# A change to a kernel

A Trainium2 kernel in raw Bass for eight cores. Each change is traced through the code before it is run; then its result is given, and at the end why.

## The inputs

From the reference program:

~~~python
D_MODEL = 1024
BATCH = 8
SEQ = 2048
DEPTH = 1
DEC_BATCH = 128
DEC_SEQ = 1
PAST_LEN = 16384
PAGE_SIZE = 128
D_A = D_MODEL
G_A = 8
D_B = D_MODEL
G_B = 8
DG_B = D_B // G_B
CHUNK = 128
CONV_W = 3
D_FF = 2816
P_DIM = 256
N_IN = 3 * D_A + 2 * D_B + 2 * D_MODEL
EPS = 1e-6
kernel_name = "hybrid_shortconv_gmlp_convffn_step"
def setup_inputs(seed: int = 0) -> dict:
    key = jax.random.key(seed)
    ks = jax.random.split(key, 24)
    f32 = jnp.float32
    def nrm(k, shape, scale):
        return jax.random.normal(k, shape, f32) * scale
    def gain(k, shape):
        return 1.0 + 0.05 * jax.random.normal(k, shape, f32)
    return {
        "x_prompt": nrm(ks[0], (BATCH, SEQ, D_MODEL), 1.0),
        "x_sample": nrm(ks[1], (DEC_BATCH, DEC_SEQ, D_MODEL), 1.0),
        "p_prompt": nrm(ks[2], (DEPTH, BATCH, SEQ, P_DIM), 1.0),
        "p_sample": nrm(ks[3], (DEPTH, DEC_BATCH, DEC_SEQ, P_DIM), 1.0),
        "state_conv_a": nrm(ks[4], (DEPTH, DEC_BATCH, CONV_W - 1, D_A), 1.0),
        "state_conv_ffn": nrm(ks[5], (DEPTH, DEC_BATCH, CONV_W - 1, 2 * D_FF), 1.0),
        "g_mix": gain(ks[6], (DEPTH, D_MODEL)),
        "w_in": nrm(ks[7], (DEPTH, D_MODEL, N_IN), D_MODEL ** -0.5),
        "w_conv_a": nrm(ks[8], (DEPTH, CONV_W, D_A), CONV_W ** -0.5),
        "w_out_a": nrm(ks[9], (DEPTH, D_A, D_MODEL), D_A ** -0.5),
        "g_v": gain(ks[10], (DEPTH, D_B)),
        "w_spatial": nrm(ks[11], (DEPTH, G_B, CHUNK, CHUNK), CHUNK ** -0.5),
        "b_spatial": 1.0 + 0.05 * jax.random.normal(ks[12], (DEPTH, G_B, CHUNK), f32),
        "w_out_b": nrm(ks[13], (DEPTH, D_B, D_MODEL), D_B ** -0.5),
        "w_o": nrm(ks[14], (DEPTH, D_MODEL, D_MODEL), 0.5 * D_MODEL ** -0.5),
        "g_ffn": gain(ks[15], (DEPTH, D_MODEL)),
        "w_up": nrm(ks[16], (DEPTH, D_MODEL, 2 * D_FF), D_MODEL ** -0.5),
        "w_conv_ffn": nrm(ks[17], (DEPTH, CONV_W, 2 * D_FF), CONV_W ** -0.5),
        "w_down": nrm(ks[18], (DEPTH, D_FF, D_MODEL), 0.5 * D_FF ** -0.5),
        "g_ple": gain(ks[19], (DEPTH, D_MODEL)),
        "w_ple_gate": nrm(ks[20], (DEPTH, D_MODEL, D_MODEL), D_MODEL ** -0.5),
        "w_ple": nrm(ks[21], (DEPTH, P_DIM, D_MODEL), P_DIM ** -0.5),
        "g_final": gain(ks[22], (D_MODEL,)),
    }
~~~

## The kernel

This version passes the check below. Parts that the changes do not touch are left out, as marked.

~~~python
import contextlib
import itertools
import numpy as np
import concourse.bass as bass
import concourse.mybir as mybir
from concourse.bass_utils import run_bass_kernel_spmd
F32 = mybir.dt.float32
BF16 = mybir.dt.bfloat16
AF = mybir.ActivationFunctionType
ALU = mybir.AluOpType
D = 1024
SEQ = 2048
NS = 16
DFF = 2816
NIN = 7168
PD = 256
EPS = 1e-6
NCORES = 8
TT = 1040
WB = 1044
NCST = 128 + 56 + 132 + 8
def slab_items():
# ... lines 23 to 44 left out
ITEMS = slab_items()
ITEM_W = {"w256": 256, "w512": 512, "ple": 1024}
ITEM_OFF = list(itertools.accumulate([128 * nk * ITEM_W[kind] for kind, _, _, nk, _ in ITEMS], initial=0))
NWPK = ITEM_OFF[-1]
class Prog:
    ENGS = ("pe", "act", "dve", "pool", "sp")
    def __init__(self):
        self.ops = {e: [] for e in self.ENGS}
        self.ticket = {e: 0 for e in self.ENGS}
        self.pending = {e: False for e in self.ENGS}
        self.last_write = {}
        self.readers = {}
        self.known = {e: {} for e in self.ENGS}
        self.dma_count = {}
# ... lines 59 to 73 left out
        waits = []
# ... lines 75 to 83 left out
    def _register(self, tok, reads, writes):
        for r in reads:
            d = self.readers.setdefault(r, {})
            if d.get(tok[0], 0) < tok[1]:
                d[tok[0]] = tok[1]
        for w in writes:
            self.last_write[w] = tok
            self.readers[w] = {}
    @staticmethod
    def _flat(seq):
        out = []
        for x in seq:
            if isinstance(x, list):
                out.extend(x)
            else:
                out.append(x)
        return out
    def op(self, eng, fn, reads=(), writes=(), signal=True):
        reads = self._flat(reads); writes = self._flat(writes)
        waits = self._deps(eng, reads, writes)
        if signal:
            self.ticket[eng] += 1
            tok = (eng, self.ticket[eng])
            self.pending[eng] = False
        else:
            tok = (eng, self.ticket[eng] + 1)
            self.pending[eng] = True
        self.ops[eng].append((fn, waits, ("eng", eng) if signal else None))
        self._register(tok, reads, writes)
        return tok
    def dma(self, eng, fn, sem, reads=(), writes=(), tok_override=None):
        reads = self._flat(reads); writes = self._flat(writes)
        waits = self._deps(eng, reads, writes)
        self.dma_count[sem] = self.dma_count.get(sem, 0) + 1
        tok = tok_override or (sem, 16 * self.dma_count[sem])
        self.ops[eng].append((fn, waits, ("dma", sem)))
        self._register(tok, reads, writes)
        return tok
    def final_wait(self, eng, toks):
        deps = {}
        for k, v in toks:
            deps[k] = max(deps.get(k, 0), v)
        self.ops[eng].append((None, list(deps.items()), None))
    def sem_names(self):
        names = set(self.ENGS)
        names.update(self.dma_count.keys())
        return sorted(names)
    def emit(self, block, sems):
        engmap = {"pe": block.tensor, "act": block.scalar, "dve": block.vector,
                  "pool": block.gpsimd, "sp": block.sync}
        for e in self.ENGS:
            ops = self.ops[e]
# ... lines 136 to 138 left out
            def body(engine, ops=ops):
                for fn, waits, sig in ops:
                    for k, v in waits:
                        engine.wait_ge(sems[k], v)
                    if fn is None:
                        continue
                    ins = fn(engine)
                    if sig is not None:
                        if sig[0] == "eng":
                            ins.then_inc(sems[sig[1]], 1)
                        else:
                            ins.then_inc(sems[sig[1]], 16)
            engmap[e](body)
class Rot:
    def __init__(self, items):
        self.items = items
        self.i = 0
        self.held = set()
    def get(self, hold=False):
        while True:
            q = self.i % len(self.items)
            self.i += 1
            if q not in self.held:
                break
        if hold:
            self.held.add(q)
        return self.items[q]
    def free(self, res):
        self.held = {q for q in self.held if self.items[q][1] != res}
def bc_mid(ap, reps):
    p = [list(x) for x in ap.ap]
    return bass.AP(ap.tensor, ap.offset, [p[0], [0, reps], p[1]])
def bc_last(ap, reps):
    p = [list(x) for x in ap.ap]
    return bass.AP(ap.tensor, ap.offset, [p[0], p[1], [0, reps]])
def build_program():
    nc = bass.Bass("TRN2", target_bir_lowering=False)
    P = Prog()
    def din(name, shape):
        return nc.dram_tensor(name, list(shape), F32, kind="ExternalInput").ap()
    def dout(name, shape):
        return nc.dram_tensor(name, list(shape), F32, kind="ExternalOutput").ap()
# ... lines 181 to 192 left out
    with es:
        def sb(name, shape, dt):
            return es.enter_context(nc.sbuf_tensor("s_" + name, list(shape), dt))
# ... lines 196 to 209 left out
        cst = sb("cst", [128, NCST], F32)
        idf = cst[:, 0:128]; cols1 = cst[:, 128:184]; wcfT = cst[:, 184:316]; w00 = cst[:, 316:324]
        idb = sb("idb", [128, 128], BF16)
        ones = sb("ones", [128, 128], BF16)
        WsT = sb("WsT", [128, 8, 128], BF16)
        Ds = sb("Ds", [16, 8, 16], BF16)
        bbcw = sb("bbcw", [128, 1024], F32)
        bbc = bbcw[:, :].rearrange("p (j t) -> p j t", j=8)
# ... lines 218 to 233 left out
        PS = es.enter_context(nc.psum_tensor("pq", [128, 4096], F32))
        wideR = Rot([(wides[i], [("wd", i, 0), ("wd", i, 1)]) for i in range(8)])
        xnbR = Rot([(xnbs[i], ("xnb", i)) for i in range(6)])
        class PsRot:
            def __init__(self):
                self.i = 0
                self.held = set()
            def get(self, n=1, hold=False):
                for d in range(16):
                    s = (self.i + d) % 8
                    if s + n <= 8 and not any(b in self.held for b in range(s, s + n)):
                        break
                else:
                    raise RuntimeError("no psum banks")
                self.i = (s + n) % 8
                if hold:
                    self.held.update(range(s, s + n))
                return PS[:, s * 512:(s + n) * 512], [("ps", b) for b in range(s, s + n)]
            def free(self, res):
                for r in res:
                    self.held.discard(r[1])
            def at(self, s, n=1):
                return PS[:, s * 512:(s + n) * 512], [("ps", b) for b in range(s, s + n)]
        psR = PsRot()
        tp_ctr = [0]
        def tp_bank():
            tp_ctr[0] += 1
            return psR.at(6 + tp_ctr[0] % 2)
        stat_ctr = [0]
        def stat():
            i = stat_ctr[0]
            stat_ctr[0] += 1
            assert i < 96
            return i
        def gcols(gi):
            return cols1[:, gi * 8:gi * 8 + 8]
        def wca(tap, j):
            return cols1[:, 32 + tap * 8 + j: 32 + tap * 8 + j + 1]
        def wcf(tap, c):
            return wcfT[:, tap * 44 + c: tap * 44 + c + 1]
        def MM(out, lhsT, rhs, start, stop, reads, writes, signal):
            P.op("pe", lambda e: e.matmul(out, lhsT=lhsT, rhs=rhs, start=start, stop=stop),
                 reads=reads, writes=writes, signal=signal)
        def TP(out, in_, ident, reads, writes, signal):
            P.op("pe", lambda e: e.transpose(out=out, in_=in_, identity=ident), reads=reads, writes=writes, signal=signal)
        def ACTV(out, in_, func, reads, writes, **kw):
            P.op("act", lambda e: e.activation(out=out, in_=in_, func=func, **kw), reads=reads, writes=writes)
        def ACP(out, in_, reads, writes):
            P.op("act", lambda e: e.copy(out=out, in_=in_), reads=reads, writes=writes)
        def TTT(eng, out, in0, in1, op, reads, writes):
            P.op(eng, lambda e: e.tensor_tensor(out=out, in0=in0, in1=in1, op=op), reads=reads, writes=writes)
        def STT(out, in0, scalar, in1, op0, op1, reads, writes):
            P.op("dve", lambda e: e.scalar_tensor_tensor(out=out, in0=in0, scalar=scalar, in1=in1, op0=op0, op1=op1),
                 reads=reads, writes=writes)
        def CPY(eng, out, in_, reads, writes):
            P.op(eng, lambda e: e.tensor_copy(out=out, in_=in_), reads=reads, writes=writes)
        outs_tok = []
        def store(dst, src, sem, src_res):
            outs_tok.append(P.dma("sp", (lambda e: e.dma_start(out=dst, in_=src)), sem, reads=[src_res]))
        def sem_of(res):
            return "st%d" % res[0][1]
        all_items = ITEMS + ITEMS
        NIT = len(all_items)
        class Ring:
            def __init__(self):
                self.next_load = 0
                self.limit = 1
                self.slot_ptr = 0
                self.occupant = [None] * 8
                self.released = set()
                self.item_slot = {}
            def _try_load(self):
                i = self.next_load
                if i >= NIT or i >= self.limit:
                    return False
                kind, w, k0, nk, c0 = all_items[i]
                ns = 2 if kind == "w512" else 1
                s = self.slot_ptr
                if ns == 2 and s % 2 == 1:
                    s = (s + 1) % 8
                for q in range(ns):
                    occ = self.occupant[(s + q) % 8]
                    if occ is not None and occ not in self.released:
                        return False
                width = ITEM_W[kind]
                flat = ring[:, s:s + ns, :].rearrange("p a b -> p (a b)")
                land = flat[:, 0:nk * width]
                dst = land.rearrange("p (k n) -> p k n", k=nk)
                o = ITEM_OFF[i % len(ITEMS)]
                wsrc = wpk_d[o:o + 128 * nk * width].rearrange("(p l) -> p l", p=128)
                res = [("ring", (s + q) % 8) for q in range(ns)]
                P.dma("pool", (lambda e: e.dma_start(out=land, in_=wsrc)), f"wr{s}", writes=res)
                for q in range(ns):
                    self.occupant[(s + q) % 8] = i
                self.item_slot[i] = (dst, res)
                self.slot_ptr = (s + ns) % 8
                self.next_load += 1
                return True
            def prefetch(self):
                while self._try_load():
                    pass
            def release(self, i):
                self.released.add(i)
                self.prefetch()
        R = Ring()
        item_ctr = [0]
        def next_item():
            i = item_ctr[0]
            item_ctr[0] += 1
            R.prefetch()
            assert i in R.item_slot, (i, R.next_load)
            dst, res = R.item_slot[i]
            return i, dst, res
        def load(dst, src, sem, writes, eng="sp", reads=()):
            P.dma(eng, (lambda e: e.dma_start(out=dst, in_=src)), sem, reads=reads, writes=writes)
        def load_h(pss, t, after=()):
            r0 = pss * 1024 + t * 128
            P.dma("sp", (lambda e: e.dma_start(out=h[:, t, :], in_=x_d[r0:r0 + 128, :])), f"xh{t}", reads=after, writes=[("h", t)])
        def load_xst(t):
            r0 = 1024 + t * 128
            P.dma("sp", (lambda e: e.dma_start(out=xst[t], in_=x_d[r0:r0 + 128, :])), f"xq{t}",
                  reads=["R1busy"], writes=[("xst", t)])
        load(cst[:, :], cst_d[:, :], "ldcst", ["cst"], eng="act")
        load_h(0, 0)
        load_h(0, 1)
        P.op("pool", lambda e: e.memset(mhalf[:], -0.5), writes=["mhalf"])
        P.op("pool", lambda e: e.memset(epsc[:, 0:1], EPS), writes=["epsc"])
        P.op("pool", lambda e: e.memset(epsc[:, 1:2], 4.0 * EPS), writes=["epsc"])
        R.prefetch()
        v0r = R.item_slot[0][1]
        for t, after in ((2, [("h", 0)]), (3, v0r), (4, [("h", 1)] + v0r), (5, [("h", 2)]), (6, [("h", 3)]), (7, [("h", 4)])):
            load_h(0, t, after)
        P.op("pool", lambda e: e.memset(ones[:], 1.0 / 1024.0), writes=["ones"])
        P.op("pool", lambda e: e.memset(carry_a[:], 0.0), writes=[("carry_a", j) for j in range(8)])
        ACTV(st_r[:, 95:96], mhalf[:, 0:1], AF.Gelu_apprx_tanh, ["mhalf"], [("rr", 95)])
        CPY("dve", idb[:], idf, ["cst"], ["idb"])
        def load_gain(g):
            load(gbc[:], g.partition_broadcast(128), "ldg", ["gbc"])
        def setup_loads():
            rd = [("vn", 7)]
            load(gbc[:], g_v.partition_broadcast(128), "ldg", ["gbc"], reads=rd)
            stg = [wideR.get(hold=True) for _ in range(2)]
            load(stg[0][0][:, 0:1024], w_spatial[:, :], "ldws", [stg[0][1]])
            load(stg[1][0][:, 0:128], tri_d[:, :], "ldtri", [stg[1][1]])
            load(bbcw[:, :], b_spatial.rearrange("j t -> (j t)").partition_broadcast(128), "ldbb", ["bbc"])
            load(saT[:].rearrange("p s r j -> p (s r j)"), sa_d[:, :], "ldsa", ["saT"])
            load(sfT[:].rearrange("p s r c -> p (s r c)"), sf_d[:, :], "ldsf", ["sfT"])
            load(hs[:].rearrange("p k s -> p (k s)"), xs_d[:, :], "ldxs", ["hs"])
            load(gfbc[:], g_final.partition_broadcast(128), "ldgf", ["gfbc"])
            return stg
        def setup_spatial(stg):
            (ws, wsr), (tr, trr) = stg
            TTT("dve", WsT[:], ws[:, 0:1024].rearrange("p (j t) -> p j t", j=8), bc_mid(tr[:, 0:128], 8), ALU.mult, [wsr, trr], ["WsT"])
            for j in range(8):
                P.op("dve", lambda e, j=j: e.tensor_scalar_mul(out=Ds[:, j, :], in0=idf[0:16, 0:16], scalar1=w00[0:16, j:j + 1]),
                     reads=["cst"], writes=["Ds"])
            wideR.free(wsr)
            wideR.free(trr)
        def sumsq(src, reads, junk, junk_res, rows, scale=1.0 / 32.0):
            si = stat()
            ACTV(junk, src, AF.Square, reads, [junk_res, ("ss", si)], scale=scale, accum_out=st_ss[0:rows, si:si + 1])
            return si
        def rstd_col(si, rows, e4=0):
            ss = st_ss[0:rows, si:si + 1]
            TTT("pool", ss, ss, epsc[0:rows, e4:e4 + 1], ALU.add, [("ss", si), "epsc"], [("ss", si)])
            TTT("pool", st_r[0:rows, si:si + 1], ss, mhalf[0:rows, 0:1], ALU.pow, [("ss", si), "mhalf"], [("rr", si)])
        class TileNorm:
            def __init__(self, src, src_res, rows, col0, tile, gi, dma=True, junk=None, eng="dve"):
                self.src, self.src_res, self.rows, self.col0, self.tile, self.gi = src, src_res, rows, col0, tile, gi
                self.dma, self.junk, self.eng = dma, junk, eng
                self.xb = None
            def take(self):
                if self.xb is None:
                    self.xb, self.xbr = xnbR.get(hold=True)
            def sq(self):
                if self.junk is None:
                    self.take()
                    junk, jres = self.xb, self.xbr
                else:
                    junk, jres = self.junk
                self.si = sumsq(self.src, [self.src_res], junk[0:self.rows, 0:D], jres, self.rows)
                rstd_col(self.si, self.rows, 1 if self.gi else 0)
            def scale(self):
                self.take()
                out, r = self.xb[0:self.rows, :], st_r[0:self.rows, self.si:self.si + 1]
                rd = [self.src_res, ("rr", self.si)]
                if self.dma:
                    STT(out, self.src, r, gbc[0:self.rows, :], ALU.mult, ALU.mult, rd + ["gbc"], [self.xbr])
                    dst = xn[:, :, self.col0:self.col0 + self.rows]
                    P.dma("sp", lambda e: e.dma_start_transpose(out=dst, in_=out), f"tr{self.tile}", reads=[self.xbr], writes=[("xn", self.tile)])
                    xnbR.free(self.xbr)
                elif self.eng == "act":
                    ACTV(out, self.src, AF.Identity, rd, [self.xbr], scale=r)
                else:
                    P.op("dve", lambda e: e.tensor_scalar_mul(out=out, in0=self.src, scalar1=r), reads=rd, writes=[self.xbr])
            def tp(self, bank=None):
                pz, pzr = bank if bank is not None else tp_bank()
                pzb = pz.bitcast(BF16)
                r = self.rows
                for k in range(8):
                    TP(pzb[:, k * r:(k + 1) * r], self.xb[0:r, k * 128:(k + 1) * 128], idb[0:r, 0:r], [self.xbr, "idb"], pzr, k == 7)
                TTT("dve", xn[:, :, self.col0:self.col0 + r], pzb[:, 0:8 * r].rearrange("p (k t) -> p k t", k=8),
                    bc_last(gcols(self.gi), r), ALU.mult, pzr + ["cst"], [("xn", self.tile)])
                xnbR.free(self.xbr)
        class Pipe:
            def __init__(self):
                self.q = []
                self.unscaled = []
            def push(self, tn):
                tn.sq()
                self.scale()
                self.unscaled.append(tn)
                if not tn.dma:
                    self.q.append(tn)
            def scale(self):
                while self.unscaled:
                    self.unscaled.pop(0).scale()
            def pop_tp(self, bank=None):
                self.q.pop(0).tp(bank)
        def xtiles(c0, n):
            return [("xn", t) for t in range(c0 // 128, (c0 + n - 1) // 128 + 1)]
        def proj(pt, ptr, wv, wres, u, src, src_res, c0, n):
            for k in range(8):
                MM(pt[:, 0:n], wv[:, k, u * 128:(u + 1) * 128], src[:, k, c0:c0 + n], k == 0, k == 7, wres + src_res, ptr, k == 7)
        def sample_sq():
            sq, sqr = xnbR.get()
            sq3 = sq[:, 0:8 * NS].rearrange("p (k s) -> p k s", k=8)
            ACTV(sq3, hs[:, :, :], AF.Square, ["hs"], [sqr])
            return sq3, sqr
        def sample_norm(gi, out, sqp, bank):
            sq3, sqr = sqp
            pz, pzr = bank
            for k in range(8):
                MM(pz[:, 0:NS], ones[:], sq3[:, k, :], k == 0, k == 7, [sqr, "ones"], pzr, k == 7)
            P.op("dve", lambda e: e.tensor_scalar_add(out=rsS[:, 0, :], in0=pz[:, 0:NS], scalar1=4.0 * EPS if gi else EPS), reads=pzr, writes=["rsS0"])
            TTT("pool", rsS[:, 1, :], rsS[:, 0, :], mhalf[:, :], ALU.pow, ["rsS0", "mhalf"], ["rsS1"])
            wd, wdr = wideR.get(hold=True)
            t3 = wd[:, 0:8 * NS].rearrange("p (k s) -> p k s", k=8)
            def finish():
                TTT("dve", t3, hs[:, :, :], bc_mid(rsS[:, 1, :], 8), ALU.mult, ["hs", "rsS1"], [wdr])
                dst, dst_res = (t3, [wdr]) if out is None else out
                TTT("dve", dst, t3, bc_last(gcols(gi), NS), ALU.mult, [wdr, "cst"], dst_res)
                wideR.free(wdr)
                return wd, wdr
            return finish
        pipeA = Pipe()
        def A_push(pss, t):
            if pss == 0:
                pipeA.push(TileNorm(h[:, t, :], ("h", t), 128, t * 128, t, 0, dma=False))
            else:
                pipeA.push(TileNorm(xst[t], ("xst", t), 128, t * 128, t, 0, dma=False, eng="act"))
        vit = {}
        v_si = {}
        b_ctr = [0]
        def B_mm(pss, half, t):
            if half not in vit:
                vit[half] = next_item()
            _, wv, wres = vit[half]
            rows = NS if t == 8 else 128
            pz, pzr = psR.at(b_ctr[0] % 6)
            b_ctr[0] += 1
            for k in range(8):
                MM(pz[0:rows, :], xn[:, k, t * 128:t * 128 + rows], wv[:, k, :], k == 0, k == 7, wres + [("xn", t)], pzr, k == 7)
            ACTV(vn3[0:rows, t, half * 512:(half + 1) * 512], pz[0:rows, :], AF.Gelu_apprx_tanh, pzr, [("vn", t)])
            if half == 1:
                jk, jkr = xnbR.get()
                v_si[t] = sumsq(vn3[0:rows, t, :], [("vn", t)], jk[0:rows, :], jkr, rows)
                rstd_col(v_si[t], rows)
        def V_norm(pss, t):
            rows = NS if t == 8 else 128
            si = v_si[t]
            if pss == 1 and t >= 7:
                ob, obr = wideR.get()
                STT(ob[0:rows, 0:D], vn3[0:rows, t, :], st_r[0:rows, si:si + 1], gbc[0:rows, :], ALU.mult, ALU.mult,
                    [("vn", t), ("rr", si), "gbc"], [obr])
                store(cv_d[:, :] if t == 7 else cvs_d[:, :], ob[0:rows, 0:D], sem_of(obr), obr)
            STT(vn3[0:rows, t, :], vn3[0:rows, t, :], st_r[0:rows, si:si + 1], gbc[0:rows, :], ALU.mult, ALU.mult,
                [("vn", t), ("rr", si), "gbc"], [("vn", t)])
        heads = []
        for t in range(8):
            jk, jkr = wideR.get()
            heads.append(TileNorm(h[:, t, :], ("h", t), 128, t * 128, t, 0, dma=False, junk=(jk[:, 0:512].bitcast(BF16), jkr)))
            heads[t].sq()
            if t == 5:
                R.limit = 2
                R.prefetch()
        R.limit = NIT
        R.prefetch()
        heads[0].scale()
        heads[1].scale()
        heads[0].tp()
        heads[1].tp()
        heads[2].scale()
        for t in range(8):
            B_mm(0, 0, t)
            if t + 3 < 8:
                heads[t + 3].scale()
            if t + 2 < 8:
                heads[t + 2].tp()
        stg = setup_loads()
        for t in range(8):
            B_mm(0, 1, t)
        for half in range(2):
            R.release(vit.pop(half)[0])
        for pss in range(2):
            samp = pss == 1
            if samp:
                blocks = [(0, 347), (347, 347), (694, 346)]
            else:
                blocks = [(0, 512), (512, 512)]
            NB = len(blocks)
            ntile = 9 if samp else 8
            vjobs = [8] * (ntile - 8) + list(range(8))
            for jp in range(4):
                ix, wx, wxr = next_item()
                ic, wc, wcr = next_item()
                ib, wb, wbr = next_item()
                for u in range(2):
                    j = jp * 2 + u
                    tx, txr = wideR.get(); cx, cxr = wideR.get()
                    if pss == 0:
                        P.op("pool", lambda e, cx=cx: e.memset(cx[:, 0:2], 0.0), writes=[cxr])
                    else:
                        CPY("pool", cx[:, 0:2], carry_a[:, :, j], [("carry_a", j)], [cxr])
                    for bi, (c0, n) in enumerate(blocks):
                        pX, pXr = psR.get()
                        proj(pX, pXr, wx, wxr, u, xn, xtiles(c0, n), c0, n)
                        ACP(tx[:, c0:c0 + n], pX[:, 0:n], pXr, [txr])
                    for bi, (c0, n) in enumerate(blocks):
                        pC, pCr = psR.get()
                        proj(pC, pCr, wc, wcr, u, xn, xtiles(c0, n), c0, n)
                        TTT("dve", cx[:, 2 + c0:2 + c0 + n], pC[:, 0:n], tx[:, c0:c0 + n], ALU.mult, pCr + [txr], [cxr])
                    CPY("pool", carry_a[:, :, j], cx[:, 1024:1026], [cxr], [("carry_a", j)])
                    ACTV(tx[:, 0:1024], cx[:, 0:1024], AF.Identity, [cxr, "cst"], [txr], scale=wca(0, j))
                    STT(tx[:, 0:1024], cx[:, 1:1025], wca(1, j), tx[:, 0:1024], ALU.mult, ALU.add, [cxr, txr, "cst"], [txr])
                    STT(tx[:, 0:1024], cx[:, 2:1026], wca(2, j), tx[:, 0:1024], ALU.mult, ALU.add, [cxr, txr, "cst"], [txr])
                    if samp:
                        STT(tx[:, 1024:1040], cx[:, 1026:1042], wca(2, j), sacca[:, j, :], ALU.mult, ALU.add,
                            [cxr, "sacca", "cst"], [txr])
                        CPY("pool", saT[:, :, 1, j], cx[:, 1026:1042], [cxr, "saT"], [("saTo", j)])
                    for bi, (c0, n) in enumerate(blocks):
                        pB, pBr = psR.get()
                        proj(pB, pBr, wb, wbr, u, xn, xtiles(c0, n), c0, n)
                        TTT("dve", ab[:, j, c0:c0 + n], pB[:, 0:n], tx[:, c0:c0 + n], ALU.mult, pBr + [txr], [("ab", j, bi)])
                    for _ in range(2 if j >= 1 else 0):
                        if vjobs:
                            V_norm(pss, vjobs.pop(0))
                            if not vjobs:
                                load_gain(g_ffn)
                    if pss == 0 and j == 4:
                        setup_spatial(stg)
                R.release(ix); R.release(ic); R.release(ib)
            for jp in range(4):
                iu, wu, wur = next_item()
                for u in range(2):
                    j = jp * 2 + u
                    tu, tur = wideR.get(); ts_, tsr = wideR.get()
                    for bi, (c0, n) in enumerate(blocks):
                        pU, pUr = psR.get()
                        proj(pU, pUr, wu, wur, u, xn, xtiles(c0, n), c0, n)
                        ACTV(tu[:, c0:c0 + n], pU[:, 0:n], AF.Gelu_apprx_tanh, pUr, [tur])
                    pS, pSr = psR.get(2)
                    for t in range(8):
                        MM(pS[:, t * 128:(t + 1) * 128], vn3[:, t, j * 128:(j + 1) * 128], WsT[:, j, :], True, True,
                           [("vn", t), "WsT"], [pSr[t // 4]], t % 4 == 3)
                    TTT("dve", ts_[:, 0:1024].rearrange("p (a t) -> p a t", a=8), pS.rearrange("p (a t) -> p a t", a=8),
                        bc_mid(bbc[:, j, :], 8), ALU.add, pSr + ["bbc"], [tsr])
                    TTT("dve", us[:, j, 0:1024], ts_[:, 0:1024], tu[:, 0:1024], ALU.mult, [tsr, tur], [("us", j)])
                    if samp:
                        pq, pqr = psR.get()
                        MM(pq[:, 0:NS], vn3[0:NS, 8, j * 128:(j + 1) * 128], Ds[:, j, :], True, True, [("vn", 8), "Ds"], pqr, True)
                        STT(us[:, j, 1024:1040], pq[:, 0:NS], bbc[:, j, 0:1], tu[:, 1024:1040], ALU.add, ALU.mult,
                            pqr + [tur, "bbc"], [("us", j)])
                R.release(iu)
            if pss == 0:
                def wv(o, n):
                    return bc_last(o, n)
                sv = [saT[:, :, r, :].rearrange("p s j -> p j s") for r in range(2)]
# ... lines 612 to 621 left out
                TTT("dve", saccf[:], saccf[:], t23, ALU.add, ["saccf", t2r], ["saccf"])
                CPY("pool", saT[:, :, 0, :], saT[:, :, 1, :], ["saT", "sacca"], ["saT"])
                CPY("pool", sfT[:, :, 0, :], sfT[:, :, 1, :], ["sfT", "saccf"], ["sfT"])
            else:
                store(ca_d[:, :], carry_a[:].rearrange("p r j -> p (r j)"), "stca", [("carry_a", j) for j in range(8)])
                store(cas_d[:, :], saT[:].rearrange("p s r j -> p (s r j)"), "stcas", ["saT"] + [("saTo", j) for j in range(8)])
            P.dma("pool", (lambda e, pss=pss: e.dma_start(out=pT[:, :, 0:1024], in_=p_d[:, :, pss * 1024:(pss + 1) * 1024])),
                  "pl", writes=[("pT", 0)])
            if samp:
                P.dma("pool", (lambda e: e.dma_start(out=pT[:, :, 1024:1040], in_=ps_d[:, :, :])), "pls", writes=[("pT", 2)])
            for ip in range(4):
                iga, wga, wgar = next_item()
# ... lines 634 to 636 left out
                for u in range(2):
                    i = ip * 2 + u
                    for bi, (c0, n) in enumerate(blocks):
                        pGA, pGAr = psR.get(); pGB, pGBr = psR.get(); pYA, pYAr = psR.get(); pYB, pYBr = psR.get()
                        proj(pGA, pGAr, wga, wgar, u, xn, xtiles(c0, n), c0, n)
                        proj(pGB, pGBr, wgb, wgbr, u, xn, xtiles(c0, n), c0, n)
# ... lines 643 to 650 left out
                        STT(tB[:, 0:n], tB[:, 0:n], 1.0, pYB[:, 0:n], ALU.add, ALU.mult, [rb] + pYBr, [rb])
                        TTT("pool", m3[:, i, c0:c0 + n], tA[:, 0:n], tB[:, 0:n], ALU.add, [ra, rb], [("m", i, bi)])
                for it in (iga, igb, ioa, iob):
                    R.release(it)
# ... lines 655 to 658 left out
            for t in range(8):
                mres = [("m", k, bi) for bi, (c0, n) in enumerate(blocks) if c0 < (t + 1) * 128 and c0 + n > t * 128 for k in range(8)]
                pO, pOr = psR.at(2 * (t % 3), 2)
                for half in range(2):
                    _, wv_, wvr = wo[half]
                    for k in range(8):
                        MM(pO[:, half * 512:(half + 1) * 512], m3[:, k, t * 128:(t + 1) * 128], wv_[:, k, :], k == 0, k == 7,
                           wvr + mres, [pOr[half]], k == 7)
                if samp and t == 1:
                    pOs, pOsr = psR.at(7)
                    for i in range(8):
                        _, wv_, wvr = wo[i // 4]
                        for k in range(8):
                            MM(pOs[:, i * NS:(i + 1) * NS], wv_[:, k, (i % 4) * 128:(i % 4 + 1) * 128], m3[:, k, 1024:1040], k == 0, k == 7,
                               wvr + [("m", k2, NB - 1) for k2 in range(8)], pOsr, k == 7)
                STT(h[:, t, :], h[:, t, :], 2.0, pO, ALU.mult, ALU.add, pOr + [("h", t)], [("h", t)])
                pipe.push(TileNorm(h[:, t, :], ("h", t), 128, t * 128, t, 1, dma=t < 6))
                if t == 6:
                    load_gain(g_ple)
# ... lines 678 to 680 left out
                if samp and t == 3:
                    s_fin = sample_norm(1, (xn[:, :, 1024:1040], [("xn", 8)]), sqp, psR.at(7))
                if samp and t == 4:
                    s_fin()
# ... lines 685 to 696 left out
            def up_mm(pp, ppr, wv_, wvr, u, q):
                proj(pp[:, q * 512:(q + 1) * 512], [ppr[q]], wv_, wvr, u, xn, xtiles(q * 512, 512), q * 512, 512)
            def up_conv(pp, ppr, cc):
                acc, accr = wideR.get()
                a = acc[:, 0:1024]
                ACTV(a, pp, AF.Identity, ppr + ["cst"], [accr], scale=wcf(2, cc))
                ACP(carry_f[:, :, cc], pp[:, 1022:1024], ppr + (["corr"] if pss == 1 else []), [("carry_f", cc)])
                STT(a[:, 1:1024], pp[:, 0:1023], wcf(1, cc), a[:, 1:1024], ALU.mult, ALU.add,
                    ppr + [accr, "cst", ("carry_f", cc)], [accr])
                STT(a[:, 2:1024], pp[:, 0:1022], wcf(0, cc), a[:, 2:1024], ALU.mult, ALU.add, ppr + [accr, "cst"], [accr])
                if pss == 1:
                    TTT("dve", a[:, 0:2], a[:, 0:2], corr[:, cc, :], ALU.add, [accr, "corr"], [accr])
                return a, accr
            def up_gate(c, fa, fb):
                def run():
                    ACTV(fa[0], fa[0], AF.Gelu_apprx_tanh, [fa[1]], [fa[1]])
                    TTT("pool", act[:, c, 0:1024], fa[0], fb[0], ALU.mult, [fa[1], fb[1]], [("act", c)])
                return run
            def up_sample(c, wa, war, wb, wbr, u):
                pz, pzr = psR.at(6)
                proj(pz, pzr, wa, war, u, xn, [("xn", 8)], 1024, NS)
                proj(pz[:, NS:2 * NS], pzr, wb, wbr, u, xn, [("xn", 8)], 1024, NS)
                o = sfT[:, 0, 1, c:c + 1]
                dst = bass.AP(o.tensor, o.offset, [[NS * 2 * 44, 128], [22, 2], [88, NS]])
                ACP(dst, pz[:, 0:2 * NS].rearrange("p (a s) -> p a s", a=2), pzr + ["sfT"], [("sfTo", c), ("sfTo", c + 22)])
            npair = 3 if samp else 4
            pair_ctr = [0]
            def new_pair():
                q = pair_ctr[0] % npair
                pair_ctr[0] += 1
                return psR.at(2 * q, 2)
            for cp in range(11):
                ia, wa, war = next_item()
# ... lines 730 to 742 left out
                for o in order:
                    if o == "T6":
                        pipe.pop_tp(psR.at(6 if samp else 7))
                    elif o == "T7":
                        pipe.pop_tp(psR.at(7 if samp else 5))
                    elif o in ("S0", "S1"):
                        u = int(o[1])
# ... lines 750 to 785 left out
            for half in range(2):
                its = [next_item() for _ in range(3)]
                hc = slice(half * 512, (half + 1) * 512)
                for grp in range(2):
                    bk = [psR.at(grp * 4 + q) for q in range(4)]
                    if samp and grp == 1:
                        pHs, pHsr = psR.at(2)
                    for q in range(3):
                        _, wv_, wvr = its[q]
                        lo, hi = q * 8, min(22, q * 8 + 8)
                        for tt in range(4):
                            t = grp * 4 + tt
                            pp, ppr = bk[tt]
                            for c in range(lo, hi):
                                MM(pp, act[:, c, t * 128:(t + 1) * 128], wv_[:, c - lo, :], c == 0, c == 21,
                                   wvr + [("act", c)], ppr + (["R1busy"] if c == 21 else []), c == hi - 1)
                            if q == 2:
# ... lines 803 to 805 left out
                        if samp and grp == 1:
                            for i in range(4):
                                for c in range(lo, hi):
                                    MM(pHs[:, i * NS:(i + 1) * NS], wv_[:, c - lo, i * 128:(i + 1) * 128], act[:, c, 1024:1040],
                                       i == 0 and c == 0, i == 3 and c == 21, wvr + [("act", "s")],
                                       pHsr + (["R1busy"] if c == 21 else []), c == hi - 1)
# ... lines 812 to 814 left out
                        if pss == 0 and half == 0:
                            if (grp, q) == (0, 2):
                                sqp = sample_sq()
                            if (grp, q) == (1, 0):
                                s_fin = sample_norm(0, (xn[:, :, 1024:1040], [("xn", 8)]), sqp, psR.at(0))
                            if (grp, q) == (1, 1):
                                s_fin()
# ... lines 822 to 833 left out
            def y_sq(rec):
                t, tg, tgr = rec
                jk, jkr = xnbR.get()
                si = sumsq(tg[:, 0:D], [tgr], jk[:, :], jkr, 128)
                rstd_col(si, 128, 1)
                return (t, tg, tgr, si)
            def y_out(rec):
                t, tg, tgr, si = rec
                STT(tg[:, 0:D], tg[:, 0:D], st_r[:, si:si + 1], gfbc[:, :], ALU.mult, ALU.mult, [tgr, ("rr", si), "gfbc"], [tgr])
                store(y_d[pss * 1024 + t * 128:pss * 1024 + (t + 1) * 128, :], tg[:, 0:D], sem_of(tgr), tgr)
            def sample_I(i0, i1):
                for i in range(i0, i1):
                    for k in range(8):
                        MM(pIs[:, i * NS:(i + 1) * NS], wg[i // 4][1][:, k, (i % 4) * 128:(i % 4 + 1) * 128], xn[:, k, 1024:1040], k == 0, k == 7,
                           wg[i // 4][2] + [("xn", 8)], pIsr, k == 7)
                    for k in range(2):
                        MM(pIs[:, 128 + i * NS:128 + (i + 1) * NS], wpl[:, k, i * 128:(i + 1) * 128], pT[:, k, 1024:1040], k == 0, k == 1,
                           wplr + [("pT", 2)], pIsr, k == 1)
            def sample_tail():
                tg, tgr = wideR.get()
                ACTV(tg[:, 0:128], pIs[:, 0:128], AF.Tanh, pIsr, [tgr], scale=0.5)
                STT(tg[:, 0:128], tg[:, 0:128], 1.0, pIs[:, 128:256], ALU.add, ALU.mult, [tgr] + pIsr, [tgr])
                TTT("dve", hsf, tg[:, 0:128], hsf, ALU.add, [tgr, "hs"], ["hs"])
                return sample_sq()
            def y_last(tg, tgr, pG, pGr, pE, pEr, t):
# ... lines 859 to 866 left out
                for half in range(2):
# ... lines 868 to 871 left out
                    more, mres = (epsc[:, 1:2], "epsc") if half == 0 else (st_ss[:, si[0]:si[0] + 1], ("ss", si[0]))
                    TTT("pool", ss, ss, more, ALU.add, [("ss", si[half]), mres], [("ss", si[half])])
                TTT("pool", st_r[:, si[1]:si[1] + 1], st_ss[:, si[1]:si[1] + 1], mhalf[:, 0:1], ALU.pow,
                    [("ss", si[1]), "mhalf"], [("rr", si[1])])
                yield
# ... lines 877 to 881 left out
            def pair():
                pr[0] += 1
                return psR.at(2 * ((pr[0] - 1) % 3), 2)
            plus = []
            normed = []
            for t in range(8):
                tr = slice(t * 128, (t + 1) * 128)
                pG, pGr = pair()
                pE, pEr = pair()
# ... lines 891 to 893 left out
                for op, half in ((0, 0), (1, 0), (0, 1), (1, 1)) if last else ((0, 0), (0, 1), (1, 0), (1, 1)):
                    if op == 0:
                        _, wv_, wvr = wg[half]
                        for k in range(8):
                            MM(pG[:, half * 512:(half + 1) * 512], xn[:, k, tr], wv_[:, k, :], k == 0, k == 7, wvr + [("xn", t)], [pGr[half]], k == 7)
                    else:
                        for k in range(2):
                            MM(pE[:, half * 512:(half + 1) * 512], pT[:, k, tr], wpl[:, k, half * 512:(half + 1) * 512], k == 0, k == 1,
                               wplr + [("pT", 0)], [pEr[half]], k == 1)
                if last:
# ... lines 904 to 917 left out
                STT(tg[:, 0:D], tg[:, 0:D], 1.0, pE, ALU.add, ALU.mult, [tgr] + pEr, [tgr])
                TTT("dve" if samp and t >= 4 else "pool", tg[:, 0:D], tg[:, 0:D], h[:, t, :], ALU.add, [tgr, ("h", t)], [tgr])
                plus.append((t, tg, tgr))
                while len(normed) > (0 if samp and t >= 5 else 1):
# ... lines 922 to 925 left out
                if pss == 0 and t > 0:
                    A_push(1, t - 1)
                    if len(pipeA.q) > 2:
                        pipeA.pop_tp(psR.at(7) if t < 5 else None)
                if samp:
                    if t == 0:
                        s_fin = sample_norm(2, (xn[:, :, 1024:1040], [("xn", 8)]), sqp, psR.at(7))
                    if t == 1:
                        s_fin()
                    if t in (2, 3):
                        pIs, pIsr = psR.at(7)
                        sample_I((t - 2) * 4, (t - 2) * 4 + 4)
                    if t == 3:
                        sqp = sample_tail()
                    if t == 4:
                        s_fin = sample_norm(3, None, sqp, psR.at(7))
                    if t == 5:
                        wd, wdr = s_fin()
# ... lines 944 to 970 left out
        sems = {n: es.enter_context(nc.semaphore(n)) for n in P.sem_names()}
# ... lines 972 to 974 left out
_CACHE = {}
def by_channel(a):
    n = a.shape[-1] // 128
    return a.reshape(-1, n, 128).transpose(2, 0, 1).reshape(128, -1)
def by_row(a, rows):
    return a.reshape(128, rows, -1).transpose(1, 2, 0).reshape(rows, -1)
def make_in_maps(x_prompt, x_sample, p_prompt, p_sample, state_conv_a, state_conv_ffn,
                 g_mix, w_in, w_conv_a, w_out_a, g_v, w_spatial, b_spatial, w_out_b, w_o,
                 g_ffn, w_up, w_conv_ffn, w_down, g_ple, w_ple_gate, w_ple, g_final):
    f = lambda a: np.ascontiguousarray(np.asarray(a, dtype=np.float32))
    by = lambda a: by_channel(np.asarray(a, dtype=np.float32))
    cst = np.concatenate([np.eye(128, dtype=np.float32), by(g_mix[0]), by(g_ffn[0]), by(g_ple[0]), by(g_final), by(w_conv_a[0]),
                          by(w_conv_ffn[0]), np.broadcast_to(np.asarray(w_spatial[0], dtype=np.float32)[:, 0, 0], (128, 8))], axis=1)
    ws = {"w_in": w_in, "w_out_a": w_out_a, "w_out_b": w_out_b, "w_o": w_o, "w_up": w_up, "w_down": w_down,
          "w_ple_gate": w_ple_gate, "w_ple": w_ple}
    ws = {n: np.asarray(a[0], dtype=np.float32) for n, a in ws.items()}
    wpk = np.concatenate([ws[n][k0 * 128:(k0 + nk) * 128, c0:c0 + ITEM_W[kind]].reshape(nk, 128, -1).transpose(1, 0, 2).ravel()
                          for kind, n, k0, nk, c0 in ITEMS])
    shared = {
        "g_v": f(g_v[0]), "g_ffn": f(g_ffn[0]), "g_ple": f(g_ple[0]), "g_final": f(g_final), "cst": f(cst), "tri": np.triu(np.ones((128, 128), dtype=np.float32)),
        "wpk": wpk, "w_spatial": f(np.asarray(w_spatial[0]).transpose(2, 0, 1).reshape(128, 1024)), "b_spatial": f(b_spatial[0]),
    }
# ... lines 997 to 1007 left out
def kernel(x_prompt, x_sample, p_prompt, p_sample, state_conv_a, state_conv_ffn,
# ... lines 1009 to 1013 left out
    in_maps = make_in_maps(x_prompt, x_sample, p_prompt, p_sample, state_conv_a, state_conv_ffn,
                           g_mix, w_in, w_conv_a, w_out_a, g_v, w_spatial, b_spatial, w_out_b, w_o,
                           g_ffn, w_up, w_conv_ffn, w_down, g_ple, w_ple_gate, w_ple, g_final)
    res = run_bass_kernel_spmd(nc, in_maps, core_ids=list(range(NCORES)))
    rs_ = res.results
    y_prompt = np.stack([rs_[c]["y"] for c in range(NCORES)])
    y_sample = np.concatenate([rs_[c]["ys"].reshape(128, 8, NS).transpose(2, 1, 0).reshape(NS, D) for c in range(NCORES)])[:, None, :]
# ... lines 1021 to 1029 left out
~~~

## The check

Each version is built for the chip and then run in the instruction-level simulator with its race detector on. The run must end, and the outputs must be finite and agree with the reference within bounds. A version can fail by a data race, a semaphore race, a deadlock, NaN or inf, wrong values, a read of memory that it has not written, or a refusal by the build. The simulator fills memory that was never written with NaN and refuses most reads of bytes that still belong to an earlier tile. The race detector takes semaphore waits and drains, with what follows from them, as order. Queue order serves between TensorE's matmuls and transposes, except in the row-tile case below; on another engine it does not order a compute instruction's write after an earlier compute instruction's read, whatever the distance. It also counts as data races, when nothing orders them, two engines on one PSUM bank and 32-partition quadrant, reads included; two matmuls from different row tiles of one tiling mode into one bank and quadrant; and two Pool instructions in which different Q7 cores both read or both write the same 16 partitions, the cores being counted from each operand's start partition. A wait on an engine's compute instruction covers its earlier compute instructions. Most reads of SBUF or PSUM bytes last written under another tensor's name are refused, padding included.

## Change 1, to the kernel above

~~~diff
--- before.py
+++ after.py
@@ -322,7 +322,12 @@
                 o = ITEM_OFF[i % len(ITEMS)]
                 wsrc = wpk_d[o:o + 128 * nk * width].rearrange("(p l) -> p l", p=128)
                 res = [("ring", (s + q) % 8) for q in range(ns)]
-                P.dma("pool", (lambda e: e.dma_start(out=land, in_=wsrc)), f"wr{s}", writes=res)
+                if i == 0:
+                    for q, wr in ((0, ["v0a"]), (1, res)):
+                        P.dma("pool", (lambda e, q=q: e.dma_start(out=land[:, q * 2048:(q + 1) * 2048], in_=wsrc[:, q * 2048:(q + 1) * 2048])),
+                              f"wr{s}", writes=wr)
+                else:
+                    P.dma("pool", (lambda e: e.dma_start(out=land, in_=wsrc)), f"wr{s}", writes=res)
                 for q in range(ns):
                     self.occupant[(s + q) % 8] = i
                 self.item_slot[i] = (dst, res)
@@ -360,8 +365,7 @@
         P.op("pool", lambda e: e.memset(epsc[:, 0:1], EPS), writes=["epsc"])
         P.op("pool", lambda e: e.memset(epsc[:, 1:2], 4.0 * EPS), writes=["epsc"])
         R.prefetch()
-        v0r = R.item_slot[0][1]
-        for t, after in ((2, [("h", 0)]), (3, v0r), (4, [("h", 1)] + v0r), (5, [("h", 2)]), (6, [("h", 3)]), (7, [("h", 4)])):
+        for t, after in ((2, ["v0a"]), (3, [("h", 1), "v0a"]), (4, [("h", 2)]), (5, [("h", 3)]), (6, [("h", 4)]), (7, [("h", 5)])):
             load_h(0, t, after)
         P.op("pool", lambda e: e.memset(ones[:], 1.0 / 1024.0), writes=["ones"])
         P.op("pool", lambda e: e.memset(carry_a[:], 0.0), writes=[("carry_a", j) for j in range(8)])
@@ -383,9 +387,9 @@
             return stg
         def setup_spatial(stg):
             (ws, wsr), (tr, trr) = stg
-            TTT("dve", WsT[:], ws[:, 0:1024].rearrange("p (j t) -> p j t", j=8), bc_mid(tr[:, 0:128], 8), ALU.mult, [wsr, trr], ["WsT"])
+            TTT("pool", WsT[:], ws[:, 0:1024].rearrange("p (j t) -> p j t", j=8), bc_mid(tr[:, 0:128], 8), ALU.mult, [wsr, trr], ["WsT"])
             for j in range(8):
-                P.op("dve", lambda e, j=j: e.tensor_scalar_mul(out=Ds[:, j, :], in0=idf[0:16, 0:16], scalar1=w00[0:16, j:j + 1]),
+                P.op("pool", lambda e, j=j: e.tensor_scalar_mul(out=Ds[:, j, :], in0=idf[0:16, 0:16], scalar1=w00[0:16, j:j + 1]),
                      reads=["cst"], writes=["Ds"])
             wideR.free(wsr)
             wideR.free(trr)
@@ -521,8 +525,14 @@
         R.prefetch()
         heads[0].scale()
         heads[1].scale()
+        def warm(n):
+            pw, pwr = psR.at(5)
+            for q in range(n):
+                MM(pw[:, 0:128], ones[:], idb[:], True, True, ["ones", "idb"], pwr, q == n - 1)
         heads[0].tp()
+        warm(18)
         heads[1].tp()
+        warm(18)
         heads[2].scale()
         for t in range(8):
             B_mm(0, 0, t)
~~~

### Trace

1. Hunks in order.
 - Hunk 1: ring item 0 is loaded by two Pool DMAs of 2048 columns each. Both use semaphore `wr0`; the first writes `"v0a"`, the second writes `res`.
 - Hunk 2: the gates of `load_h(0, t)` for t = 2..7 change. Tiles 2 and 3 now wait on `"v0a"`, and `v0r` is gone.
 - Hunk 3: `WsT` and the eight `Ds` pieces move from the DVE to Pool.
 - Hunk 4: `warm(18)` is added twice, as matmuls into PSUM bank 5 from `ones` and `idb`.

2. Item 0 shape. The first `next_item()` is in `B_mm(0, 0, 0)`, which uses `wv[:, k, :]` for k 0..7 into a full bank of 512 columns. So item 0 is `w512` with nk = 8 and nk * width = 4096. The slices 0:2048 and 2048:4096 cover it exactly. `wsrc` is viewed as [128, 4096], so both slices match in shape. `i == 0` holds once; item `len(ITEMS)` in the second pass takes the else branch. The split moves the same bytes as before.

3. Do the matmuls see both halves? The first DMA makes `dma_count["wr0"]` 1 and its token ("wr0", 16), registered under `"v0a"` only. The second makes the count 2 and its token ("wr0", 32), registered under ("ring", 0) and ("ring", 1). `B_mm` reads `wres`, so its wait is `wr0 >= 32`, the total of both DMAs. That value needs all increments of both, so the weights are complete. A later load into slot 0 gets 48 from the same counter, and it is issued only after its predecessor's readers. The data side closes with `tok = tok_override or (sem, 16 * self.dma_count[sem])`.

4. Who waits on the intermediate value 16? `load_h(0, 2, ["v0a"])` passes `reads=after`, so its dependency is the last write of `"v0a"`, ("wr0", 16). The SP queue therefore executes `wait_ge(wr0, 16)` before the DMA for tile 2. For tile 3 the gate is ("h", 1) plus the same token, possibly elided by `known`. That makes at least one wait at 16 on a semaphore that climbs to 32.

5. Is the second DMA ordered after the first completes? Its call is `P.dma("pool", ..., "wr0", writes=res)` with no reads. The only prior state that `_deps` could use is the last write or readers of ("ring", 0) and ("ring", 1). Nothing wrote or read those yet, because the first DMA registered `"v0a"` instead. `_deps` is partly left out, but `dma` hands it only eng, reads and writes, never the semaphore. No resource joins the two calls, so no wait between them follows from the printed lines. Pool issues both back to back and both are in flight.

6. What does `wr0 >= 16` then mean? The Trainium skill's DMA page says each of 16 engines posts its own +1 when its share lands, and that two DMAs in flight on one semaphore let the later one's early engine completions fill the count. For example, 10 increments from the first half and 6 from the second reach 16 while the first is incomplete. The page gives no order across the 16 engines. So the wait at 16 can be met by different sets of increments, and the queue does not order them.

7. Does it also corrupt data? The waiting DMA writes `h[:, 2, :]` from `x_d` and touches no ring bytes, so an early pass starts a load sooner and nothing more. No stale byte follows, but the wait itself is ambiguous, and the check counts that as a semaphore race.

8. Comparison with the other gates. `v0r` formerly carried ("wr0", 16) when only one DMA had used `wr0`, and the next use of slot 0 came much later. `("h", t)` for t = 1..5 each sit on their own `xh{t}`, with one DMA outstanding, so those waits are unambiguous. SP order for t = 4..7 waits on h 2..5, all already issued; no cycle arises, since the Pool DMAs wait on nothing from SP.

9. Pool move of `WsT`. Operands: `ws` and `tr` in wide SBUF buffers, `WsT` bf16 in SBUF. Pool has no PSUM operand here. The reads `[wsr, trr]` give waits on `ldws` and `ldtri`. All operands start at partition 0, so the same Q7 core serves the same partitions. Readers of `WsT` on PE take the Pool token. Wide buffers are freed afterwards, and their next writer waits on the registered Pool readers.

10. Pool move of `Ds`. Sixteen partitions from 0, a [16, 1] scalar from `cst`, reads `"cst"`, writes `"Ds"` eight times at disjoint columns. Start partitions agree again. The `Ds` matmul reads `"Ds"` and waits on the last Pool ticket, which covers the earlier ones.

11. `warm`. Bank 5 is not 6 or 7, which `tp_bank` uses. The operands are [128, 128] bf16 in SBUF, out is [128, 128] fp32 in one bank, start and stop true. `ones` was set by the Pool memset and `idb` by the DVE copy, both issued in program order before and both named in reads. Nobody reads bank 5 until `B_mm` with b_ctr = 5, whose first matmul has start true. Before that the only accessor is TensorE, so no second engine meets the bank. Signal falls on the 18th matmul of each call, so no ticket is left pending.

12. Weighing. The data paths, Pool moves and warm matmuls close. The wait `wr0 >= 16` taken by SP for tile 2, against two unordered DMAs both incrementing `wr0`, does not. It is present from the first microseconds and independent of data, so the forecast is a semaphore race as the first failure. The remaining doubt is whether the detector treats two DMAs on one Pool queue as ordered in their increments.

Verdict before the run: it fails with a semaphore race (chance of passing: 10 in 100).

### Result

The version failed with a semaphore race.

~~~text
SemaphoreRace: SP (I-11614) waits for semaphore $139 wr0 >= 16, which can be met by Pool (I-10550) (incremented it to 16) and also by Pool (I-10551) (incremented it to 32): on hardware the wait may pass after either.
~~~

## Trying a fix

Steps 4 to 6 found it: SP (I-11614) waits for wr0 >= 16, while both halves, Pool (I-10550) and Pool (I-10551), increment wr0. The first half needs its own semaphore, and the B_mm reads of wres must then cover both tokens.

~~~diff
--- before.py
+++ after.py
@@ -324,7 +324,7 @@
                 res = [("ring", (s + q) % 8) for q in range(ns)]
                 if i == 0:
-                    for q, wr in ((0, ["v0a"]), (1, res)):
+                    for q, sem, wr in ((0, "wv0", ["v0a", res[0]]), (1, f"wr{s}", [res[1]])):
                         P.dma("pool", (lambda e, q=q: e.dma_start(out=land[:, q * 2048:(q + 1) * 2048], in_=wsrc[:, q * 2048:(q + 1) * 2048])),
-                              f"wr{s}", writes=wr)
+                              sem, writes=wr)
                 else:
                     P.dma("pool", (lambda e: e.dma_start(out=land, in_=wsrc)), f"wr{s}", writes=res)
~~~

Only the first half increments wv0, so SP's wait at 16 has one source. The item's matmuls read both ring resources and therefore wait for wv0 and wr0; later slot loads come after those readers. The cost is one more semaphore. The remaining risk is a fault hidden behind the first, in the Pool moves or the warm matmuls, which the trace found ordered. Chance of passing: 88 in 100.

The patched version passed the check.

The run confirms that the patch leaves no race that the check finds; the patched version was not run on a chip. It cures the fault: `wv0` has one incrementing DMA, and `wres` carries the tokens of both halves to the matmuls. No wait is added between the halves, so their overlap stays, as do the early gates, the Pool moves and `warm`, which no run tested alone.

## Why change 1 failed

The deciding rule is the check's semaphore rule: where a wait counts on a DMA's increment, an increment that it did not count is safe only if ordered after the wait or after the increments that it counted; the second half's is neither. Before, one DMA alone could bring `wr0` to 16.

By the code, a chip would get right data (not run): the ambiguous wait gates only loads of `h` tiles, while the matmuls wait for 32.

The trace in hindsight. The cause was the reported one, and steps 4 to 6 decided it. The recount agrees: 2 × 2048 = 4096 columns, tokens 16 and 32, and 48 for the next load that uses `wr0`. In the patched version those tokens are 16 on `wv0` and 16 on `wr0`, and that next load brings `wr0` to 32.

Step 5 rested partly on `_deps`, whose body is left out; the message bears it out. The first result settles the doubt in step 12: issue on one Pool queue does not order the two DMAs' increments for the detector. The Pool moves and the `warm` matmuls, closed in steps 9 to 11, are unchanged in the patched version, which passed.

To carry over. When one DMA is split into two on the same semaphore, look for any wait on the intermediate count while both can be in flight. If one half moves to its own semaphore, check that consumers of the whole buffer wait on both.
